# Attention units scored two at a time on the tensor engine, with the gate, softmax and value work reordered around the pairs

A Trainium2 kernel in raw Bass, reviewed for correctness before it was run.

## The reference

~~~python
import jax, jax.numpy as jnp
from jax import lax
import numpy as np
D_MODEL = 1024
BATCH = 1
SEQ = 256
DEPTH = 1
HEAD_DIM = 64
ROT_DIM = HEAD_DIM // 4
ROPE_THETA = 500000.0
N_HEADS_A = 8
MOBA_BLOCK = 256
MOBA_TOPK = 3
MOBA_CHUNK = 64
DIL_PAIRS = ((128, 1), (512, 4), (2048, 16))
HEADS_PER_GROUP_B = 4
N_HEADS_B = HEADS_PER_GROUP_B * len(DIL_PAIRS)
WIDTH_A = N_HEADS_A * HEAD_DIM
WIDTH_B = N_HEADS_B * HEAD_DIM
WIDTH_B_OUT = HEADS_PER_GROUP_B * HEAD_DIM
IN_COLS = 3 * WIDTH_A + 3 * WIDTH_B + 2 * D_MODEL
N_EXPERTS = 32
TOP_K = 4
D_FF = D_MODEL
SWIGLU_LIMIT = 7.0
SWIGLU_ALPHA = 1.702
EXPERT_BLOCK = 128
NORM_EPS = 1e-5
kernel_name = "moba_dilated_gated_moe_hybrid"
def rmsnorm(x, g):
    xf = x.astype(jnp.float32)
    y = xf * lax.rsqrt(jnp.mean(xf * xf, axis=-1, keepdims=True) + NORM_EPS)
    return (y * g.astype(jnp.float32)).astype(x.dtype)
def partial_rope(x, pos):
    half = ROT_DIM // 2
    inv = jnp.float32(ROPE_THETA) ** (-jnp.arange(half, dtype=jnp.float32) / half)
    ang = pos.astype(jnp.float32)[:, None] * inv[None, :]
    cos = jnp.cos(ang)[None, :, None, :]
    sin = jnp.sin(ang)[None, :, None, :]
    xr = x[..., :ROT_DIM].astype(jnp.float32)
    x1, x2 = xr[..., :half], xr[..., half:]
    rot = jnp.concatenate([x1 * cos - x2 * sin, x2 * cos + x1 * sin], axis=-1).astype(x.dtype)
    return jnp.concatenate([rot, x[..., ROT_DIM:]], axis=-1)
def attend(s, mask, v, eq):
    s = jnp.where(mask, s, -jnp.inf)
    m = jnp.max(s, axis=-1, keepdims=True)
    m = jnp.where(jnp.isfinite(m), m, 0.0)
    p = jnp.exp(s - m)
    l = jnp.sum(p, axis=-1, keepdims=True)
    o = jnp.einsum(eq, p, v.astype(jnp.float32)) / jnp.maximum(l, 1.0)
    lse = jnp.where(l[..., 0] > 0, m[..., 0] + jnp.log(jnp.maximum(l[..., 0], 1.0)), -jnp.inf)
    return o, lse
def moba_attention(q, k, v):
    B_, S_, H, Dh = q.shape
    nb = -(-S_ // MOBA_BLOCK)
    S_p = nb * MOBA_BLOCK
    pad = ((0, 0), (0, S_p - S_), (0, 0), (0, 0))
    q, k, v = [jnp.pad(t, pad).transpose(0, 2, 1, 3) for t in (q, k, v)]
    scale = HEAD_DIM ** -0.5
    qb = q.reshape(B_, H, nb, MOBA_BLOCK, Dh)
    kb = k.reshape(B_, H, nb, MOBA_BLOCK, Dh)
    vb = v.reshape(B_, H, nb, MOBA_BLOCK, Dh)
    s_own = jnp.einsum('bhnqd,bhnkd->bhnqk', qb, kb).astype(jnp.float32) * scale
    causal = jnp.tril(jnp.ones((MOBA_BLOCK, MOBA_BLOCK), dtype=bool))
    o_own, lse_own = attend(s_own, causal, vb, 'bhnqk,bhnkd->bhnqd')
    o_own = o_own.reshape(B_, H, S_p, Dh)
    lse_own = lse_own.reshape(B_, H, S_p)
    k_mean = jnp.mean(kb.astype(jnp.float32), axis=3)
    gate = jnp.einsum('bhsd,bhnd->bhsn', q.astype(jnp.float32), k_mean)
    q_blk = jnp.arange(S_p) // MOBA_BLOCK
    past = jnp.arange(nb)[None, :] < q_blk[:, None]
    gate = jnp.where(past, gate, -jnp.inf)
    k_sel = min(MOBA_TOPK, nb)
    g_val, g_idx = lax.top_k(gate, k_sel)
    g_ok = jnp.isfinite(g_val)
    nc = S_p // MOBA_CHUNK
    def to_chunks(t):
        return jnp.moveaxis(t.reshape(B_, H, nc, MOBA_CHUNK, *t.shape[3:]), 2, 0)
    gather_blocks = jax.vmap(jax.vmap(lambda blocks, idx: blocks[idx]))
    def past_chunk(args):
        qc, ic, okc = args
        kg = gather_blocks(kb, ic).reshape(B_, H, MOBA_CHUNK, k_sel * MOBA_BLOCK, Dh)
        vg = gather_blocks(vb, ic).reshape(B_, H, MOBA_CHUNK, k_sel * MOBA_BLOCK, Dh)
        s = jnp.einsum('bhqd,bhqnd->bhqn', qc, kg).astype(jnp.float32) * scale
        mask = jnp.repeat(okc, MOBA_BLOCK, axis=-1)
        return attend(s, mask, vg, 'bhqn,bhqnd->bhqd')
    o_past, lse_past = lax.map(past_chunk, (to_chunks(q), to_chunks(g_idx), to_chunks(g_ok)))
    o_past = jnp.moveaxis(o_past, 0, 2).reshape(B_, H, S_p, Dh)
    lse_past = jnp.moveaxis(lse_past, 0, 2).reshape(B_, H, S_p)
    lse = jnp.logaddexp(lse_own, lse_past)
    o = o_own * jnp.exp(lse_own - lse)[..., None] + o_past * jnp.exp(lse_past - lse)[..., None]
    return o.transpose(0, 2, 1, 3)[:, :S_].reshape(B_, S_, H * Dh).astype(v.dtype)
def dilated_group(q, k, v, window, dilation):
    B_, S_, Hg, Dh = q.shape
    band = window // dilation
    span = dilation * band
    S_p = -(-S_ // span) * span
    L = S_p // dilation
    nb = L // band
    scale = HEAD_DIM ** -0.5
    def to_sub(t):
        t = jnp.pad(t, ((0, 0), (0, S_p - S_), (0, 0), (0, 0)))
        t = t.reshape(B_, L, dilation, Hg, Dh).transpose(0, 2, 3, 1, 4)
        return t.reshape(B_, dilation, Hg, nb, band, Dh)
    def with_prev(t):
        prev = jnp.pad(t, ((0, 0), (0, 0), (0, 0), (1, 0), (0, 0), (0, 0)))[:, :, :, :-1]
        return jnp.concatenate([prev, t], axis=4)
    qs, ks, vs = to_sub(q), to_sub(k), to_sub(v)
    kw, vw = with_prev(ks), with_prev(vs)
    s = jnp.einsum('brhnqd,brhnkd->brhnqk', qs, kw).astype(jnp.float32) * scale
    qi = jnp.arange(band)[:, None]
    kj = jnp.arange(2 * band)[None, :]
    dist = qi + band - kj
    in_band = (dist >= 0) & (dist <= band)
    no_prev = (jnp.arange(nb) == 0)[:, None, None] & (kj < band)[None]
    mask = in_band[None] & ~no_prev
    o, lse = attend(s, mask, vw, 'brhnqk,brhnkd->brhnqd')
    o = o.reshape(B_, dilation, Hg, L, Dh).transpose(0, 3, 1, 2, 4).reshape(B_, S_p, Hg, Dh)[:, :S_]
    lse = lse.reshape(B_, dilation, Hg, L).transpose(0, 3, 1, 2).reshape(B_, S_p, Hg)[:, :S_]
    return o, lse
def dilated_attention(q, k, v):
    B_, S_ = q.shape[:2]
    outs, lses = [], []
    for g, (win, dil) in enumerate(DIL_PAIRS):
        sl = slice(g * HEADS_PER_GROUP_B, (g + 1) * HEADS_PER_GROUP_B)
        o, l = dilated_group(q[:, :, sl], k[:, :, sl], v[:, :, sl], win, dil)
        outs.append(o)
        lses.append(l)
    o = jnp.stack(outs)
    wts = jax.nn.softmax(jnp.stack(lses), axis=0)
    out = jnp.sum(wts[..., None] * o, axis=0)
    return out.reshape(B_, S_, WIDTH_B_OUT).astype(v.dtype)
def moe_ffn(h, w_router, b_router, w_gate, b_gate, w_up, b_up, w_down, b_down):
    B_, S_, D = h.shape
    T = B_ * S_
    xt = h.reshape(T, D)
    logits = (xt @ w_router).astype(jnp.float32) + b_router.astype(jnp.float32)
    top_val, top_idx = lax.top_k(logits, TOP_K)
    probs = jax.nn.softmax(top_val, axis=-1)
    n_assign = T * TOP_K
    flat_e = top_idx.reshape(-1)
    flat_tok = jnp.repeat(jnp.arange(T, dtype=jnp.int32), TOP_K)
    flat_p = probs.reshape(-1)
    order = jnp.argsort(flat_e)
    e_sorted = flat_e[order]
    counts = jnp.bincount(flat_e, length=N_EXPERTS)
    padded = (counts + EXPERT_BLOCK - 1) // EXPERT_BLOCK * EXPERT_BLOCK
    start = jnp.cumsum(counts) - counts
    pend = jnp.cumsum(padded)
    pstart = pend - padded
    dest = pstart[e_sorted] + (jnp.arange(n_assign) - start[e_sorted])
    n_rows = -(-n_assign // EXPERT_BLOCK) * EXPERT_BLOCK + N_EXPERTS * EXPERT_BLOCK
    row_tok = jnp.zeros((n_rows,), jnp.int32).at[dest].set(flat_tok[order])
    row_p = jnp.zeros((n_rows,), jnp.float32).at[dest].set(flat_p[order])
    n_blk = n_rows // EXPERT_BLOCK
    blk_expert = jnp.minimum(jnp.searchsorted(pend, jnp.arange(n_blk) * EXPERT_BLOCK, side='right'),
                             N_EXPERTS - 1)
    x_rows = xt[row_tok].reshape(n_blk, EXPERT_BLOCK, D)
    def expert_block(args):
        xb, e = args
        g = xb @ w_gate[e] + b_gate[e]
        u = xb @ w_up[e] + b_up[e]
        g = jnp.minimum(g, SWIGLU_LIMIT)
        u = jnp.clip(u, -SWIGLU_LIMIT, SWIGLU_LIMIT)
        a = g * jax.nn.sigmoid(SWIGLU_ALPHA * g) * (u + 1.0)
        return a @ w_down[e] + b_down[e]
    y_rows = lax.map(expert_block, (x_rows, blk_expert)).reshape(n_rows, D)
    y = jax.ops.segment_sum(y_rows * row_p[:, None].astype(y_rows.dtype), row_tok, num_segments=T)
    return y.reshape(B_, S_, D).astype(h.dtype)
def setup_inputs(seed: int = 0) -> dict:
    key = jax.random.key(seed)
    ks = jax.random.split(key, 20)
    f32 = jnp.float32
    nrm = lambda k, shape, s: jax.random.normal(k, shape, f32) * s
    L, D, E, F = DEPTH, D_MODEL, N_EXPERTS, D_FF
    return {
        "x": nrm(ks[0], (BATCH, SEQ, D), 1.0),
        "ln_mix_g": 1.0 + nrm(ks[1], (L, D), 0.02),
        "w_in": nrm(ks[2], (L, D, IN_COLS), D ** -0.5),
        "b_gate_a": nrm(ks[3], (L, D), 0.02),
        "b_gate_b": nrm(ks[4], (L, D), 0.02),
        "w_o_a": nrm(ks[5], (L, WIDTH_A, D), WIDTH_A ** -0.5),
        "w_o_b": nrm(ks[6], (L, WIDTH_B_OUT, D), WIDTH_B_OUT ** -0.5),
        "w_out": nrm(ks[7], (L, D, D), D ** -0.5),
        "ln_ffn_g": 1.0 + nrm(ks[8], (L, D), 0.02),
        "w_router": nrm(ks[9], (L, D, E), D ** -0.5),
        "b_router": nrm(ks[10], (L, E), 0.01),
        "w_gate": nrm(ks[11], (L, E, D, F), D ** -0.5),
        "b_gate": nrm(ks[12], (L, E, F), 0.01),
        "w_up": nrm(ks[13], (L, E, D, F), D ** -0.5),
        "b_up": nrm(ks[14], (L, E, F), 0.01),
        "w_down": nrm(ks[15], (L, E, F, D), F ** -0.5),
        "b_down": nrm(ks[16], (L, E, D), 0.01),
        "ln_final_g": 1.0 + nrm(ks[17], (D,), 0.02),
    }
def reference(x, ln_mix_g, w_in, b_gate_a, b_gate_b, w_o_a, w_o_b, w_out, ln_ffn_g,
              w_router, b_router, w_gate, b_gate, w_up, b_up, w_down, b_down, ln_final_g):
    B_, S_, _ = x.shape
    pos = jnp.arange(S_)
    splits = [WIDTH_A, 2 * WIDTH_A, 3 * WIDTH_A,
              3 * WIDTH_A + WIDTH_B, 3 * WIDTH_A + 2 * WIDTH_B, 3 * WIDTH_A + 3 * WIDTH_B,
              3 * WIDTH_A + 3 * WIDTH_B + D_MODEL]
    for l in range(DEPTH):
        h = rmsnorm(x, ln_mix_g[l])
        proj = h @ w_in[l]
        qa, ka, va, qb, kb, vb, ga, gb = jnp.split(proj, splits, axis=-1)
        heads = lambda t, n: t.reshape(B_, S_, n, HEAD_DIM)
        qa = partial_rope(heads(qa, N_HEADS_A), pos)
        ka = partial_rope(heads(ka, N_HEADS_A), pos)
        qb = partial_rope(heads(qb, N_HEADS_B), pos)
        kb = partial_rope(heads(kb, N_HEADS_B), pos)
        o_a = moba_attention(qa, ka, heads(va, N_HEADS_A))
        o_b = dilated_attention(qb, kb, heads(vb, N_HEADS_B))
        mix = (jax.nn.sigmoid(ga + b_gate_a[l]) * (o_a @ w_o_a[l])
               + jax.nn.sigmoid(gb + b_gate_b[l]) * (o_b @ w_o_b[l]))
        x = x + mix @ w_out[l]
        h = rmsnorm(x, ln_ffn_g[l])
        x = x + moe_ffn(h, w_router[l], b_router[l], w_gate[l], b_gate[l], w_up[l], b_up[l],
                        w_down[l], b_down[l])
    return rmsnorm(x, ln_final_g)
_drawn_inputs = setup_inputs
def setup_inputs(seed=0):
    import zlib
    import numpy as np
    out = dict(_drawn_inputs(seed))
    spreads = {}
    factors = {'b_gate_a': 8.0,
     'b_gate_b': 21.472,
     'b_gate': 23.994,
     'b_up': 34.946,
     'b_down': 22.798,
     'ln_final_g': 23.799,
     'ln_mix_g': 2.675,
     'b_router': 3.093}
    for name, (base, spread) in spreads.items():
        noise = np.random.default_rng([zlib.crc32(name.encode()), seed]).standard_normal(out[name].shape)
        drawn = base * np.exp(spread * noise) if base else spread * noise
        out[name] = __import__('jax').numpy.asarray(drawn.astype(out[name].dtype))
    for name, factor in factors.items():
        out[name] = (out[name] * factor).astype(out[name].dtype)
    return out
~~~

## The kernel before

This version passed the check below.

Parts that the change does not touch are left out, as marked.

~~~python
from contextlib import ExitStack
import concourse.bass as bass
from concourse import mybir
P = 128
D = 1024
KT = D // P
SEQ = 256
NB = SEQ // P
HD = 64
HEADS_A = 8
HEADS_G = 4
DILATIONS = (1, 4, 16)
BAND = 128
NG = len(DILATIONS)
WIDTH_A = HEADS_A * HD
WIDTH_B = NG * HEADS_G * HD
QKV = 3 * WIDTH_A + 3 * WIDTH_B
ROT = 16
SCALE = HD ** -0.5
EPS = 1e-5
E = 32
TOP_K = 4
SLOTS = 64
MAX_OVER = SEQ * TOP_K // (SLOTS + 1)
PIECES = 6
RING = 9
RUN = 4
PARTS = 4
LIMIT = 7.0
ALPHA = 1.702
FAR = 4096.0
HIDE = -1.0e30
# ... lines 33 to 36 left out
ALU = mybir.AluOpType
ACT = mybir.ActivationFunctionType
AX = mybir.AxisListType
CHUNK = 512
QK_CHUNKS = {0: 0, 1: 4, 3: 8, 4: 12, 5: 16}
V_CHUNKS = {2: (0, 512), 6: (512, 512), 7: (1024, 256)}
GATE_CHUNK0 = 8
N_CHUNKS = 12
CHUNK_COL = [0, 512, 1024, 1536, 2048, 2560, 3072, 3584, 3840, 4352, 4864, 5376]
QA, KA, QB, KB = 0, 4, 8, 14
C_ID, C_TRI, C_ONE, C_IOTA, C_EID, C_COS, C_SIN, C_PAIR = 0, 128, 256, 384, 448, 449, 481, 513
N_CONST = 577
MASK_A = [(0, 128), (128, 256)]
MASK_B = [(384, 384), (768, 768)]
N_MASK = 1536
# ... lines 52 to 78 left out
def layer(nc, x, ln_mix_g, w_in, b_gate_a, b_gate_b, w_o_a, w_o_b, w_out, ln_ffn_g, w_router, b_router,
          w_gate, b_gate, w_up, b_up, w_down, b_down, ln_final_g, consts, masks, out):
    ctx = ExitStack()
    def sb(name, shape, dt=F32):
        return ctx.enter_context(nc.sbuf_tensor(name, shape, dt))
    def sem(name):
        return ctx.enter_context(nc.semaphore(name))
    with ctx:
# ... lines 87 to 167 left out
        ps = ctx.enter_context(nc.psum_tensor("ps", [P, 8, 512], F32))
        G, U, X, DN, Y = 0, 1, 2, 3, 4
        PROJ = ((0, 1), (4, 5))
        MIX = (0, 1, 6, 7)
# ... lines 172 to 177 left out
        ld_mix, ld_cst, ld_msk, ld_rows, ld_small = sem("ld_mix"), sem("ld_cst"), sem("ld_msk"), sem("ld_rows"), sem("ld_small")
        ld_first = [sem(f"ld_first{q}") for q in range(PARTS)]
        ld_chunk = [sem(f"ld_chunk{s}") for s in range(4)]
        ld_wo, ld_wout, ld_gfin, ld_bdn = sem("ld_wo"), sem("ld_wout"), sem("ld_gfin"), sem("ld_bdn")
# ... lines 182 to 189 left out
        x_turned, h_ready, h_lo_ready = sem("x_turned"), sem("h_ready"), sem("h_lo_ready")
        hi_ready, lo_ready = sem("hi_ready"), sem("lo_ready")
        proj_done, proj_read = sem("proj_done"), sem("proj_read")
        rot_step, rotated = sem("rot_step"), sem("rotated")
        qk_turned, qk_ready = sem("qk_turned"), sem("qk_ready")
        scored, soft_step, row_max, exp_done, probs_ready = sem("scored"), sem("soft_step"), sem("row_max"), sem("exp_done"), sem("probs_ready")
        p_turned, p_ready = sem("p_turned"), sem("p_ready")
        pv_done, o_ready = sem("pv_done"), sem("o_ready")
        gate_done, gate_read = sem("gate_done"), sem("gate_read")
        gates_ready = sem("gates_ready")
        mix_step, mix_ready = sem("mix_step"), sem("mix_ready")
# ... lines 201 to 224 left out
        units = [("a", h, None) for h in range(HEADS_A)]
        units += [("b", 2 * q + j, b) for q in range(HEADS_G // 2) for b in range(NB) for j in range(2)]
        N_UNITS = len(units)
        def unit_rows(u):
            kind, h, b = units[u]
            if kind == "a":
                return [(0, 0, 128, MASK_A[0][0]), (1, 128, 256, MASK_A[1][0])]
            return [(b, 0, MASK_B[b][1], MASK_B[b][0])]
        def unit_blocks(u):
            kind, h, b = units[u]
            if kind == "a":
                return [(0, 0, 0, HD * h, True, True), (1, 128, 0, HD * h, True, False),
                        (1, 256, 1, HD * h, False, True)]
            last = NG * (b + 1) - 1
            return [(b, P * (g * (b + 1) + kb), kb, WIDTH_A + HD * (HEADS_G * g + h),
                     g == 0 and kb == 0, g * (b + 1) + kb == last) for g in range(NG) for kb in range(b + 1)]
        def unit_out(u):
            kind, h, b = units[u]
            return (h // 2 if kind == "a" else 4 + h // 2), h % 2
        def width(u):
            return len(unit_blocks(u)) * P
        def parts_after(u):
            return [(GATE_CHUNK0 + 1 + u // 4, q) for q in ((0,), (1,), (2, 3), ())[u % 4]]
        n_soft = [sum(len(unit_rows(v)) for v in range(u)) for u in range(N_UNITS + 1)]
        tile_end = [0, 1, 2, 3, 5, 7]
        block = ctx.enter_context(nc.Block())
        @block.sync
        def _(sp):
# ... lines 253 to 262 left out
            sp.dma_start(cst[:], consts).then_inc(ld_cst, 16)
            for q in range(PARTS):
                sp.dma_start(slots[0][:, 2 * q:2 * q + 2, :], win_v[:, 2 * q:2 * q + 2, 0:CHUNK]).then_inc(ld_first[q], 16)
            sp.dma_start(xs[:, 1, :], x_v[1]).then_inc(ld_x[1], 16)
            for c in range(1, 4):
                chunk(c)
            for r in range(1, 3):
                sp.dma_start(rows[8 * r:8 * r + 8, :], row_v[r]).then_inc(ld_rows, 16)
            sp.dma_start(rows_f[:], ln_ffn_g[0].rearrange("(j c) -> j c", c=RUN * P)).then_inc(ld_rows, 16)
            chunk(4)
            sp.dma_start(msk, masks).then_inc(ld_msk, 16)
            for part in range(2):
                for h in range(2):
                    at = 2 * E * part + E * h
                    sp.dma_start(bias_raw[at:at + E, 0, :], b_gate[0][:, 512 * h:512 * h + 512]).then_inc(ld_bias, 16)
                    sp.dma_start(bias_raw[at:at + E, 1, :], b_up[0][:, 512 * h:512 * h + 512]).then_inc(ld_bias, 16)
            sp.dma_start(w_rt[:].rearrange("p (j r) e -> p j r e", r=RUN), w_router[0].rearrange("(j p r) e -> p j r e", p=P, r=RUN))\
              .then_inc(ld_small, 16)
            sp.dma_start(b_rt[:], b_router.broadcast_to([P, E])).then_inc(ld_small, 16)
            for c in range(5, N_CHUNKS):
                chunk(c)
            sp.wait_ge(gate_done, 8)
            sp.dma_start(woa, w_o_a[0].rearrange("(k p) n -> p k n", p=P)).then_inc(ld_wo, 16)
            sp.dma_start(wob, w_o_b[0].rearrange("(k p) n -> p k n", p=P)).then_inc(ld_wo, 16)
            for h in range(2):
                sp.wait_ge(gate_done, 12 + 4 * h)
                sp.dma_start(wo[:, 4 * h:4 * h + 4, :], w_out[0].rearrange("(k p) n -> p k n", p=P)[:, 4 * h:4 * h + 4, :])\
                  .then_inc(ld_wout, 16)
            sp.wait_ge(scored, N_UNITS)
            sp.wait_ge(row_max, n_soft[N_UNITS])
            piece(0, 0)
            sp.wait_ge(pv_done, N_UNITS // 2)
            piece(1, 0)
            for h in range(2):
                sp.dma_start(b_dn[h], b_down[0][:, 512 * h:512 * h + 512]).then_inc(ld_bdn, 16)
            sp.wait_ge(oproj_done, KT)
            for n in range(2, 6):
                piece(n, 0)
            for n in range(6, 8):
                sp.wait_ge(wo_used, 2 * (n - 5))
                piece(n, 1)
            sp.dma_start(g_fin, ln_final_g.rearrange("(a d) -> a d", a=1).broadcast_to([P, D])).then_inc(ld_gfin, 16)
            sp.wait_ge(logit_done, NB)
            piece(8, 1)
            for n in range(RING, E * PIECES):
                sp.wait_ge(pieces_used, n - RING + 1)
                piece(n, n // PIECES)
            sp.wait_ge(over_ready, 1)
            count = sp.value_load(over_i[0:1, 16:17], min_val=0, max_val=MAX_OVER)
            with sp.If(count > 0):
                with sp.Fori(0, count) as k:
                    e = sp.value_load(over_i[0:1, bass.ds(k, 1)], min_val=0, max_val=E - 1)
                    for q in range(PIECES):
                        sp.wait_ge(pieces_used, (k + E - 1) * PIECES + q + 1)
                        piece(E * PIECES + q, e)
            for b in range(NB):
# ... lines 319 to 331 left out
        def _(act):
            act.dma_start(rows[0:8, :], row_v[0]).then_inc(ld_mix, 16)
            def split_hi(c, q):
                n = V_CHUNKS[c][1] if c in V_CHUNKS else CHUNK
                act.activation(w_hi[:, c % 2, 2 * q:2 * q + 2, 0:n], slots[c % 4][:, 2 * q:2 * q + 2, 0:n], ACT.Copy)\
                   .then_inc(hi_ready, 1)
            def chunk_loaded(c):
                if c == N_CHUNKS:
# ... lines 340 to 342 left out
            def split_hi_chunk(c):
                chunk_loaded(c)
                for q in range(PARTS):
                    split_hi(c, q)
            for q in range(PARTS):
                act.wait_ge(ld_first[q], 16)
                split_hi(0, q)
# ... lines 350 to 353 left out
            for c in range(8):
                for b in range(NB):
                    act.wait_ge(proj_done, NB * c + b + 1)
                    if c in QK_CHUNKS:
                        if qk_seen >= 2:
                            act.wait_ge(qk_turned, qk_seen - 1)
                        act.activation(stage[b], ps[:, PROJ[c % 2][b], :], ACT.Copy).then_inc(proj_read, 1)
                        qk_seen += 1
                    else:
                        at, n = V_CHUNKS[c]
                        act.activation(v_tok[:, b, at:at + n], ps[:, PROJ[c % 2][b], 0:n], ACT.Copy).then_inc(proj_read, 1)
                if c + 2 <= GATE_CHUNK0:
                    split_hi_chunk(c + 2)
            def evac_gate(t):
                act.wait_ge(gate_done, t + 1)
                act.activation(gates[:, t // 8, t % 8, :], ps[:, t % 2, 0:SEQ], ACT.Identity,
                               bias=cols[:, 8 + t:9 + t]).then_inc(gate_read, 1)
            def exps(u):
                for n, (b, at, w, _m) in enumerate(unit_rows(u)):
                    s = n_soft[u] + n
                    act.wait_ge(row_max, s + 1)
                    act.activation(probs[u % 2][:, at:at + w], masked[u % 2][:, at:at + w], ACT.Exp,
                                   bias=stat[:, 20 + (s % 4):21 + (s % 4)], scale=SCALE,
                                   accum_out=stat[:, 24 + (s % 4):25 + (s % 4)]).then_inc(exp_done, 1)
# ... lines 378 to 385 left out
            tiles_out = 0
            for u in range(N_UNITS):
                if u >= 2:
                    act.wait_ge(p_turned, u - 1)
                exps(u)
                evac_gate(u)
                for c, q in parts_after(u):
                    if q == 0:
                        chunk_loaded(c)
                        act.wait_ge(gate_done, 4 * (c - GATE_CHUNK0 - 1))
                    split_hi(c, q)
                while tiles_out < len(tile_end) and 2 * tile_end[tiles_out] + 2 <= u - 1:
                    evac_o(tiles_out)
                    tiles_out += 1
            def split_o(t0, t1):
                act.wait_ge(o_ready, t1)
                act.activation(o_hi[:, t0:t1, :], o_t[:, t0:t1, :], ACT.Copy).then_inc(o_hi_ready, 1)
            act.wait_ge(gate_done, 16)
            split_o(0, 5)
            split_hi(N_CHUNKS + 1, 0)
            split_hi(N_CHUNKS + 1, 1)
            evac_o(5)
            split_o(5, 6)
            act.wait_ge(gate_read, 16)
            for v in (gates[:, :, 0:2, :], gates[:, :, 2:KT, :]):
                act.activation(v, v, ACT.Sigmoid).then_inc(gates_ready, 1)
# ... lines 412 to 434 left out
            def pair(i, first=False, last=False):
                for side in range(2):
                    n = i * 2 + side
                    item_sigmoid(n)
                    if not (last and side):
                        gathered_out(n + 1)
                    if side == 0 and not first:
                        turned_selection(i)
                    if last and side:
                        turned_selection(E // 2, bank=X)
                    turned_activation(n)
# ... lines 446 to 448 left out
            act.activation(prob_t, ps[0:E, DN, 0:SEQ], ACT.Copy).then_inc(prob_t_ready, 1)
            pair(0, first=True)
            for i in range(1, E // 2 - 1):
                pair(i)
            pair(E // 2 - 1, last=True)
            act.wait_ge(over_ready, 1)
            count = act.value_load(over_i[0:1, 16:17], min_val=0, max_val=MAX_OVER)
# ... lines 456 to 470 left out
        def _(pe):
            def turn(out_ap, in_ap):
                n = in_ap.shape[0]
                return pe.transpose(out_ap, in_ap, ident[0:n, 0:n])
            pe.wait_ge(ld_cst, 16)
            pe.wait_ge(ld_mix, 16)
# ... lines 477 to 494 left out
            def lo_by_hi(c, b, bank, n, last=False):
                pe.wait_ge(h_lo_ready, 2 * (b + 1))
                for k in range(KT):
                    mm = pe.matmul(ps[:, bank, 0:n], h_lo[:, b, k, :], w_hi[:, c % 2, k, 0:n],
                                   start=False, stop=(last and k == KT - 1))
                return mm
            def hi_by_lo(c, b, bank, n, last=False):
                for k in range(KT):
                    if k % 2 == 0:
                        pe.wait_ge(lo_ready, PARTS * c + k // 2 + 1)
                    mm = pe.matmul(ps[:, bank, 0:n], h_hi[:, b, k, :], w_lo[:, c % 4, k, 0:n],
                                   start=False, stop=(last and k == KT - 1))
                return mm
            for c in range(8):
                if c == 7:
# ... lines 510 to 512 left out
                    for r in range(RUN):
                        mm = turn(ps[:, 7, 24 + 2 * r:26 + 2 * r], every_fourth(rows_f, r))
                    mm.then_inc(rows_turned, 1)
                n = V_CHUNKS[c][1] if c in V_CHUNKS else CHUNK
                for b in range(NB):
                    bank = PROJ[c % 2][b]
                    if c == 0 and b == 0:
                        turn_input(0)
                    if c >= 2:
                        pe.wait_ge(proj_read, NB * (c - 2) + b + 1)
                    for k in range(KT):
                        if k % 4 == 0:
                            pe.wait_ge(h_ready, 2 * b + k // 4 + 1)
                        if k % 2 == 0:
                            pe.wait_ge(hi_ready, PARTS * c + k // 2 + 1)
                        pe.matmul(ps[:, bank, 0:n], h_hi[:, b, k, :], w_hi[:, c % 2, k, 0:n], start=(k == 0), stop=False)
                    if b == 0:
                        lo_by_hi(c, b, bank, n)
                        if c == 0:
                            turn_input(1)
                        mm = hi_by_lo(c, b, bank, n, last=True)
                    else:
                        hi_by_lo(c, b, bank, n)
                        mm = lo_by_hi(c, b, bank, n, last=True)
                    mm.then_inc(proj_done, 1)
                if c >= 1 and (c - 1) in QK_CHUNKS:
                    turn_qk(c - 1)
            def scores(u):
                kind, h, b = units[u]
                base = 2 + 2 * (u % 2)
                if u >= 2:
                    pe.wait_ge(p_ready, u - 1)
                elif u == 1:
                    pe.wait_ge(proj_read, NB * 8)
                if kind == "a":
                    r = HD * (h % 2)
                    q, k = qk_t[r:r + HD, QA + h // 2, :], qk_t[r:r + HD, KA + h // 2, :]
                    pe.matmul(ps[:, base, 0:128], q[:, 0:128], k[:, 0:128], start=True, stop=True)
                    mm = pe.matmul(ps[:, base, 128:384], q[:, 128:256], k[:, 0:256], start=True, stop=True)
                else:
                    keys = P * (b + 1)
                    for g in range(NG):
                        hh = HEADS_G * g + h
                        r = HD * (hh % 2)
                        q, k = qk_t[r:r + HD, QB + hh // 2, :], qk_t[r:r + HD, KB + hh // 2, :]
                        at = g * keys
                        mm = pe.matmul(ps[:, base + at // 512, at % 512:at % 512 + keys], q[:, P * b:P * b + P],
                                       k[:, 0:keys], start=True, stop=True)
                mm.then_inc(scored, 1)
            def gate_tile(t):
                c = GATE_CHUNK0 + t // 4
                if t % 4 == 0:
                    pe.wait_ge(hi_ready, PARTS * (c + 1))
                    pe.wait_ge(lo_ready, PARTS * (c + 1))
                if t >= 2:
                    pe.wait_ge(gate_read, t - 1)
                elif t == 0:
                    pe.wait_ge(proj_read, NB * 7)
                cut = slice(P * (t % 4), P * (t % 4) + P)
                for k in range(KT):
                    pe.matmul(ps[:, t % 2, 0:SEQ], w_hi[:, c % 2, k, cut], h_hi[:, :, k, :], start=(k == 0), stop=False)
                    pe.matmul(ps[:, t % 2, 0:SEQ], w_hi[:, c % 2, k, cut], h_lo[:, :, k, :], start=False, stop=False)
                    mm = pe.matmul(ps[:, t % 2, 0:SEQ], w_lo[:, c % 4, k, cut], h_hi[:, :, k, :],
                                   start=False, stop=(k == KT - 1))
                mm.then_inc(gate_done, 1)
            def turn_probs(u):
                base = 2 + 2 * (u % 2)
                pe.wait_ge(probs_ready, n_soft[u + 1])
                for (_b, at, _k, _v, _f, _l) in unit_blocks(u):
                    mm = turn(ps[:, base + at // 512, at % 512:at % 512 + P], probs[u % 2][:, at:at + P])
                mm.then_inc(p_turned, 1)
            def weigh_values(q):
                t = unit_out(2 * q)[0]
                pe.wait_ge(p_ready, 2 * q + 2)
                if t >= 2:
                    pe.wait_ge(o_ready, t - 1)
                for n in range(len(unit_blocks(2 * q))):
                    for u in (2 * q, 2 * q + 1):
                        (b, at, kb, v, first, last) = unit_blocks(u)[n]
                        half = unit_out(u)[1]
                        mm = pe.matmul(ps[HD * half:HD * half + HD, 6 + t % 2, P * b:P * b + P],
                                       v_tok[:, kb, v:v + HD], p_t[u % 2][:, at:at + P], start=first, stop=last,
                                       skip_group_check=True)
                mm.then_inc(pv_done, 1)
            pe.wait_ge(qk_ready, 10)
            pe.wait_ge(cols_ready, 2)
            scores(0)
            for u in range(N_UNITS):
                gate_tile(u)
                if u + 1 < N_UNITS:
                    scores(u + 1)
                turn_probs(u)
                if u >= 2 and u % 2 == 0:
                    weigh_values(u // 2 - 1)
            weigh_values(N_UNITS // 2 - 1)
            def mixer_product(m, tiles, columns):
                for k in tiles:
                    pe.matmul(ps[:, MIX[m % 4], columns], wo_hi[:, k, P * m:P * m + P], o_hi[:, k, :],
                              start=(k == tiles[0]), stop=False)
                    pe.matmul(ps[:, MIX[m % 4], columns], wo_hi[:, k, P * m:P * m + P], o_lo[:, k, :], start=False, stop=False)
                    mm = pe.matmul(ps[:, MIX[m % 4], columns], wo_lo[:, k, P * m:P * m + P], o_hi[:, k, :],
                                   start=False, stop=(k == tiles[-1]))
                return mm
            def mixer_a(m):
                if m < 2:
                    pe.wait_ge(gate_read, 15 + m)
                elif m >= 4:
                    pe.wait_ge(mix_ready, m - 3)
                mixer_product(m, range(0, 4), slice(0, SEQ))
            pe.wait_ge(lo_ready, PARTS * (N_CHUNKS + 1))
            pe.wait_ge(o_lo_ready, 1)
            mixer_a(0)
            for m in range(KT):
                if m == 1:
                    pe.wait_ge(o_ready, 6)
                if m + 1 < KT:
                    mixer_a(m + 1)
                if m == 0:
                    pe.wait_ge(lo_ready, PARTS * (N_CHUNKS + 1) + 2)
                    pe.wait_ge(o_lo_ready, 2)
                mixer_product(m, range(4, 6), slice(SEQ, 2 * SEQ)).then_inc(oproj_done, 1)
            pe.wait_ge(ld_wout, 32)
            def out_product(b, h, ks=range(KT)):
                for k in ks:
                    if b == 0 and h == 0:
                        pe.wait_ge(mix_ready, k + 1)
                    mm = pe.matmul(ps[:, 2 + 2 * b + h, :], mix_t[:, k, P * b:P * b + P],
                                   wo[:, k, 512 * h:512 * h + 512], start=(k == 0), stop=(k == KT - 1))
                    if (b, h) == (1, 1) and k % 2:
                        mm.then_inc(wo_used, 1)
                if k == KT - 1 and (b, h) != (1, 1):
                    mm.then_inc(wout_done, 1)
            def turn_residual(b, h):
# ... lines 646 to 650 left out
                mm.then_inc(x_turned, 1)
            def logits_of(b, ks=range(KT)):
                for k in ks:
                    if k % 4 == 0:
                        pe.wait_ge(h_ready, 4 + 2 * b + k // 4 + 1)
# ... lines 656 to 674 left out
            pe.wait_ge(chosen_ready, 1)
            pe.matmul(ps[:, X, 0:E], tri, chosen[:, 0, :], start=True, stop=True)
            pe.matmul(ps[:, X, E:2 * E], ones, chosen[:, 0, :], start=True, stop=False)
            pe.wait_ge(chosen_ready, 2)
            pe.matmul(ps[:, X, E:2 * E], tri, chosen[:, 1, :], start=False, stop=True).then_inc(pos_done, 1)
            for b in range(NB):
                mm = pe.matmul(ps[0:E, G, 0:1], chosen[:, b, :], ones[:, 0:1], start=(b == 0), stop=(b == NB - 1))
            mm.then_inc(count_done, 1)
            def gather(n):
                pe.wait_ge(sel_ready, n + 1)
                for b in range(NB):
                    for h in range(2):
                        mm = pe.matmul(ps[SLOTS * h:SLOTS * h + SLOTS, X, :], sel[:, b, :],
                                       xs[:, b, 512 * h:512 * h + 512], start=(b == 0), stop=(b == NB - 1),
                                       skip_group_check=True)
                mm.then_inc(gathered, 1)
            def turn_rows(bank, rows_ap):
                for j in range(4):
                    mm = turn(ps[:, bank, P * j:P * j + P], every_fourth(rows_ap, j))
                return mm
            def turn_gathered(n):
                pe.wait_ge(x_rows_ready, n + 1)
                turn_rows(X, x_rows).then_inc(xg_turned, 1)
            def turn_activation(n):
                pe.wait_ge(act_ready, n + 1)
                turn_rows(G, a_rows).then_inc(a_turned, 1)
            def product(m, e, bank, lhs, bias=True, again=None):
                if bias:
                    if m == 0:
                        pe.wait_ge(pick_ready, e + 1)
                    pe.matmul(ps[:, bank, :], pick_bias[:], bias_tab[:, m, :], start=True, stop=False, skip_group_check=True)
                    if m == 0:
                        pe.wait_ge(xg_ready, e + 1)
                for j in range(2):
                    n = (E if again is not None else e) * PIECES + 2 * m + j
                    pe.wait_ge(ld_ring[n % RING], (n // RING + 1 if again is None else again + (n // RING + 1)) * 16)
                    for r in range(RUN):
                        k = RUN * j + r
                        for h in range(2):
                            mm = pe.matmul(ps[SLOTS * h:SLOTS * h + SLOTS, bank, :], lhs[:, k, :],
                                           ring[n % RING][:, r, 512 * h:512 * h + 512],
                                           start=(k == 0 and not bias), stop=(k == KT - 1), skip_group_check=True)
                    mm.then_inc(pieces_used, 1)
            def down(n, again=None):
# ... lines 719 to 741 left out
            pe.wait_ge(prob_t_ready, 1)
            pe.matmul(ps[0:E, DN, 0:1], tri[0:E, 0:E], tab[:, 32:33], start=True, stop=True).then_inc(ostart_done, 1)
            def pair(i, first=False, last=False):
                for side in range(2):
# ... lines 746 to 752 left out
                    if side == 0 and first:
                        pe.wait_ge(tab_ready, 1)
                        pe.matmul(ps[:, DN, 0:33], ones[0:E, :], tab[:, 0:33], start=True, stop=True).then_inc(tab_done, 1)
                    if not (last and side):
                        turn_gathered(n + 1)
# ... lines 758 to 775 left out
            for i in range(1, E // 2 - 1):
                pair(i)
            pair(E // 2 - 1, last=True)
            pe.wait_ge(y_ready, 2 * E)
            combine(E // 2, P, y_bufs[(E // 2 - 1) % 2])
# ... lines 781 to 794 left out
        def _(dve):
# ... lines 796 to 811 left out
            def spread(col, n):
                return col.rearrange("p (k a) -> p k a", a=1).broadcast_to([P, n[0], n[1]])
            def input_out(b):
                for h in range(2):
# ... lines 816 to 825 left out
            def split_lo(c, q):
                n = V_CHUNKS[c][1] if c in V_CHUNKS else CHUNK
                dve.wait_ge(hi_ready, PARTS * c + q + 1)
                dve.tensor_tensor(w_lo[:, c % 4, 2 * q:2 * q + 2, 0:n], slots[c % 4][:, 2 * q:2 * q + 2, 0:n],
                                  w_hi[:, c % 2, 2 * q:2 * q + 2, 0:n], ALU.subtract).then_inc(lo_ready, 1)
            input_out(0)
            split_lo(0, 0)
# ... lines 833 to 842 left out
            def qk_out(c):
                nonlocal turned_out
                t0 = QK_CHUNKS[c]
                for b in range(NB):
                    dve.wait_ge(qk_turned, turned_out + 1)
                    dve.tensor_copy(qk_t[:, t0:t0 + 4, P * b:P * b + P],
                                    ps[:, 2 + b, :].rearrange("p (k t) -> p k t", t=P)).then_inc(qk_ready, 1)
                    turned_out += 1
            for c in range(8):
                for q in range(PARTS):
                    split_lo(c + 1, q)
                if c == 7:
# ... lines 855 to 858 left out
                if c in QK_CHUNKS:
                    for b in range(NB):
                        dve.wait_ge(proj_read, NB * c + b + 1)
                        s = stage[b].rearrange("p (h d) -> p h d", d=HD)
                        ra = rot_a.rearrange("p (h d) -> p h d", d=ROT)
                        rb = rot_b.rearrange("p (h d) -> p h d", d=ROT)
                        cos = cst[:, C_COS + ROT * b:C_COS + ROT * b + ROT].rearrange("p (a d) -> p a d", a=1)
                        sin = cst[:, C_SIN + ROT * b:C_SIN + ROT * b + ROT].rearrange("p (a d) -> p a d", a=1)
                        if steps:
                            dve.wait_ge(rotated, seen)
                        dve.tensor_tensor(ra, s[:, :, 0:ROT], cos.broadcast_to([P, 8, ROT]), ALU.mult).then_inc(rot_step, 1)
                        dve.tensor_tensor(rb[:, :, 0:8], s[:, :, 8:16], sin[:, :, 0:8].broadcast_to([P, 8, 8]), ALU.mult)\
                           .then_inc(rot_step, 1)
                        dve.tensor_tensor(rb[:, :, 8:16], s[:, :, 0:8], sin[:, :, 8:16].broadcast_to([P, 8, 8]), ALU.mult)\
                           .then_inc(rot_step, 1)
                        steps += 3
                        dve.wait_ge(rot_step, steps)
                        dve.tensor_tensor(s[:, :, 0:ROT], ra, rb, ALU.add).then_inc(rotated, 1)
                        seen += 1
                if c >= 1 and (c - 1) in QK_CHUNKS:
                    qk_out(c - 1)
            dve.wait_ge(ld_msk, 16)
            dve.wait_ge(qk_turned, 10)
            soft_steps = 0
            def row_maxima(u):
                nonlocal soft_steps
                base = 2 + 2 * (u % 2)
                flat = ps[:, base:base + 2, :].rearrange("p a c -> p (a c)")
                dve.wait_ge(scored, u + 1)
                if u >= 2:
                    dve.wait_ge(exp_done, n_soft[u - 1])
                for n, (b, at, w, mk) in enumerate(unit_rows(u)):
                    s = n_soft[u] + n
                    dve.tensor_tensor_reduce(masked[u % 2][:, at:at + w], flat[:, at:at + w], msk[:, mk:mk + w],
                                             1.0, HIDE, ALU.add, ALU.max, stat[:, 28 + n:29 + n]).then_inc(soft_step, 1)
                    soft_steps += 1
                    dve.wait_ge(soft_step, soft_steps)
                    if s >= 4:
                        dve.wait_ge(exp_done, s - 3)
                    dve.tensor_scalar(stat[:, 20 + (s % 4):21 + (s % 4)], stat[:, 28 + n:29 + n], -SCALE, None, ALU.mult)\
                       .then_inc(row_max, 1)
            def divide(u):
                nonlocal soft_steps
                for n, (b, at, w, _m) in enumerate(unit_rows(u)):
                    s = n_soft[u] + n
                    dve.wait_ge(exp_done, s + 1)
                    dve.reciprocal(stat[:, 34 + (s % 4):35 + (s % 4)], stat[:, 24 + (s % 4):25 + (s % 4)]).then_inc(soft_step, 1)
                    soft_steps += 1
                    dve.wait_ge(soft_step, soft_steps)
                    pr = probs[u % 2][:, at:at + w]
                    dve.tensor_scalar(pr, pr, stat[:, 34 + (s % 4):35 + (s % 4)], None, ALU.mult).then_inc(probs_ready, 1)
            def probs_out(u):
                base = 2 + 2 * (u % 2)
                w = width(u)
                dve.wait_ge(p_turned, u + 1)
                if u >= 2:
                    dve.wait_ge(pv_done, u // 2)
                dve.tensor_copy(p_t[u % 2][:, 0:w], ps[:, base:base + 2, :].rearrange("p a c -> p (a c)")[:, 0:w])\
                   .then_inc(p_ready, 1)
            dve.wait_ge(bias_hi_ready, 1)
            dve.tensor_tensor(bias_tab[2 * E:P], bias_raw[2 * E:P], bias_hi[2 * E:P], ALU.subtract).then_inc(bias_lo_ready, 1)
            row_maxima(0)
            for u in range(N_UNITS):
                divide(u)
                if u + 1 < N_UNITS:
                    row_maxima(u + 1)
                for c, q in parts_after(u):
                    split_lo(c, q)
                probs_out(u)
            def split_o(n, t0, t1):
                dve.wait_ge(o_hi_ready, n)
                dve.tensor_tensor(o_lo[:, t0:t1, :], o_t[:, t0:t1, :], o_hi[:, t0:t1, :], ALU.subtract)\
                   .then_inc(o_lo_ready, 1)
            dve.wait_ge(gate_done, 16)
            split_o(1, 0, 5)
            split_lo(N_CHUNKS + 1, 0)
            split_lo(N_CHUNKS + 1, 1)
            split_o(2, 5, 6)
            for m in range(KT):
                dve.wait_ge(gates_ready, 1 if m < 2 else 2)
                dve.wait_ge(oproj_done, m + 1)
                ta, tb = work[:, 512 * (m % 2):512 * (m % 2) + 256], work[:, 512 * (m % 2) + 256:512 * (m % 2) + 512]
                dve.tensor_tensor(ta, ps[:, MIX[m % 4], 0:SEQ], gates[:, 0, m, :], ALU.mult).then_inc(mix_step, 1)
                dve.tensor_tensor(tb, ps[:, MIX[m % 4], SEQ:2 * SEQ], gates[:, 1, m, :], ALU.mult).then_inc(mix_step, 1)
                dve.wait_ge(mix_step, 2 * m + 2)
                dve.tensor_tensor(mix_t[:, m, :], ta, tb, ALU.add).then_inc(mix_ready, 1)
            dve.wait_ge(mix_ready, KT)
            rt = 0
            def step(ins):
                nonlocal rt
                rt += 1
                ins.then_inc(rt_step, 1)
                dve.wait_ge(rt_step, rt)
            def residual(b, h):
                q = slice(512 * h, 512 * h + 512)
                if (b, h) == (1, 1):
                    dve.wait_ge(wo_used, KT // 2)
# ... lines 956 to 1019 left out
            def at_expert(tab_ap, e):
                return tab_ap[:, :, bass.ds(e, 1)].broadcast_to([P, NB, SLOTS])
            def select(n, e, slot_ids=iota_b):
                dve.tensor_tensor(sel, slot_ids, at_expert(pos, e), ALU.is_equal).then_inc(sel_step, 1)
                dve.wait_ge(sel_step, n + 1)
                dve.tensor_tensor(sel, sel, rstd_b, ALU.mult).then_inc(sel_ready, 1)
            def select_p(steps, side, e, slot_ids=iota_b):
                half = sel_p[:, :, SLOTS * side:SLOTS * side + SLOTS]
                dve.tensor_tensor(half, slot_ids, at_expert(pos, e), ALU.is_equal).then_inc(selp_step, 1)
                dve.wait_ge(selp_step, steps)
                return dve.tensor_tensor(half, half, at_expert(prob, e), ALU.mult)
            def select_pair(i):
                for side in range(2):
# ... lines 1033 to 1128 left out
_INS = ["x", "ln_mix_g", "w_in", "b_gate_a", "b_gate_b", "w_o_a", "w_o_b", "w_out", "ln_ffn_g", "w_router", "b_router",
        "w_gate", "b_gate", "w_up", "b_up", "w_down", "b_down", "ln_final_g"]
def kernel(**inputs):
# ... lines 1132 to 1139 left out
    for name, a in given.items():
        arrays[f"in_{name}_dram"] = a
        args.append(nc.dram_tensor(f"in_{name}_dram", a.shape, _mybir.dt.from_np(a.dtype), kind="ExternalInput").ap())
    out = nc.dram_tensor("out_dram", (1, SEQ, D), _mybir.dt.float32, kind="ExternalOutput").ap()
# ... lines 1144 to 1147 left out
~~~

## The change

Each even/odd pair of heads keeps its q and k on partitions 0-63 and 64-127, so the change issues the score matmuls of the two units alternately and lets them share the systolic array as two row tiles. `scored` now counts pairs. A gate tile is cut after three k-steps so that part of it covers the wait before the next pair's scores and the rest covers the row maxima. The vector engine takes both row maxima of a pair before it divides the first unit.

~~~diff
--- before.py
+++ after.py
@@ -287,9 +287,9 @@
             for h in range(2):
                 sp.wait_ge(gate_done, 12 + 4 * h)
                 sp.dma_start(wo[:, 4 * h:4 * h + 4, :], w_out[0].rearrange("(k p) n -> p k n", p=P)[:, 4 * h:4 * h + 4, :])\
                   .then_inc(ld_wout, 16)
-            sp.wait_ge(scored, N_UNITS)
+            sp.wait_ge(scored, N_UNITS // 2)
             sp.wait_ge(row_max, n_soft[N_UNITS])
             piece(0, 0)
             sp.wait_ge(pv_done, N_UNITS // 2)
             piece(1, 0)
@@ -536,46 +536,52 @@
                         mm = lo_by_hi(c, b, bank, n, last=True)
                     mm.then_inc(proj_done, 1)
                 if c >= 1 and (c - 1) in QK_CHUNKS:
                     turn_qk(c - 1)
-            def scores(u):
+            def score_parts(u):
                 kind, h, b = units[u]
                 base = 2 + 2 * (u % 2)
-                if u >= 2:
-                    pe.wait_ge(p_ready, u - 1)
-                elif u == 1:
-                    pe.wait_ge(proj_read, NB * 8)
                 if kind == "a":
                     r = HD * (h % 2)
                     q, k = qk_t[r:r + HD, QA + h // 2, :], qk_t[r:r + HD, KA + h // 2, :]
-                    pe.matmul(ps[:, base, 0:128], q[:, 0:128], k[:, 0:128], start=True, stop=True)
-                    mm = pe.matmul(ps[:, base, 128:384], q[:, 128:256], k[:, 0:256], start=True, stop=True)
+                    return [(ps[:, base, 0:128], q[:, 0:128], k[:, 0:128]),
+                            (ps[:, base, 128:384], q[:, 128:256], k[:, 0:256])]
+                keys = P * (b + 1)
+                parts = []
+                for g in range(NG):
+                    hh = HEADS_G * g + h
+                    r = HD * (hh % 2)
+                    q, k = qk_t[r:r + HD, QB + hh // 2, :], qk_t[r:r + HD, KB + hh // 2, :]
+                    at = g * keys
+                    parts.append((ps[:, base + at // 512, at % 512:at % 512 + keys], q[:, P * b:P * b + P], k[:, 0:keys]))
+                return parts
+            def scores(q):
+                if q >= 1:
+                    pe.wait_ge(p_ready, 2 * q)
                 else:
-                    keys = P * (b + 1)
-                    for g in range(NG):
-                        hh = HEADS_G * g + h
-                        r = HD * (hh % 2)
-                        q, k = qk_t[r:r + HD, QB + hh // 2, :], qk_t[r:r + HD, KB + hh // 2, :]
-                        at = g * keys
-                        mm = pe.matmul(ps[:, base + at // 512, at % 512:at % 512 + keys], q[:, P * b:P * b + P],
-                                       k[:, 0:keys], start=True, stop=True)
+                    pe.wait_ge(proj_read, NB * 8)
+                for even, odd in zip(score_parts(2 * q), score_parts(2 * q + 1)):
+                    for out_ap, lhs, rhs in (even, odd):
+                        mm = pe.matmul(out_ap, lhs, rhs, start=True, stop=True)
                 mm.then_inc(scored, 1)
-            def gate_tile(t):
+            def gate_tile(t, ks=range(KT)):
                 c = GATE_CHUNK0 + t // 4
-                if t % 4 == 0:
-                    pe.wait_ge(hi_ready, PARTS * (c + 1))
-                    pe.wait_ge(lo_ready, PARTS * (c + 1))
-                if t >= 2:
-                    pe.wait_ge(gate_read, t - 1)
-                elif t == 0:
-                    pe.wait_ge(proj_read, NB * 7)
+                if ks[0] == 0:
+                    if t % 4 == 0:
+                        pe.wait_ge(hi_ready, PARTS * (c + 1))
+                        pe.wait_ge(lo_ready, PARTS * (c + 1))
+                    if t >= 2:
+                        pe.wait_ge(gate_read, t - 1)
+                    elif t == 0:
+                        pe.wait_ge(proj_read, NB * 7)
                 cut = slice(P * (t % 4), P * (t % 4) + P)
-                for k in range(KT):
+                for k in ks:
                     pe.matmul(ps[:, t % 2, 0:SEQ], w_hi[:, c % 2, k, cut], h_hi[:, :, k, :], start=(k == 0), stop=False)
                     pe.matmul(ps[:, t % 2, 0:SEQ], w_hi[:, c % 2, k, cut], h_lo[:, :, k, :], start=False, stop=False)
                     mm = pe.matmul(ps[:, t % 2, 0:SEQ], w_lo[:, c % 4, k, cut], h_hi[:, :, k, :],
                                    start=False, stop=(k == KT - 1))
-                mm.then_inc(gate_done, 1)
+                if ks[-1] == KT - 1:
+                    mm.then_inc(gate_done, 1)
             def turn_probs(u):
                 base = 2 + 2 * (u % 2)
                 pe.wait_ge(probs_ready, n_soft[u + 1])
                 for (_b, at, _k, _v, _f, _l) in unit_blocks(u):
@@ -596,15 +602,19 @@
                 mm.then_inc(pv_done, 1)
             pe.wait_ge(qk_ready, 10)
             pe.wait_ge(cols_ready, 2)
             scores(0)
-            for u in range(N_UNITS):
-                gate_tile(u)
-                if u + 1 < N_UNITS:
-                    scores(u + 1)
-                turn_probs(u)
-                if u >= 2 and u % 2 == 0:
-                    weigh_values(u // 2 - 1)
+            gate_tile(0)
+            for q in range(N_UNITS // 2):
+                if q >= 1:
+                    weigh_values(q - 1)
+                turn_probs(2 * q)
+                gate_tile(2 * q + 1)
+                turn_probs(2 * q + 1)
+                if q + 1 < N_UNITS // 2:
+                    gate_tile(2 * q + 2, range(0, 3))
+                    scores(q + 1)
+                    gate_tile(2 * q + 2, range(3, KT))
             weigh_values(N_UNITS // 2 - 1)
             def mixer_product(m, tiles, columns):
                 for k in tiles:
                     pe.matmul(ps[:, MIX[m % 4], columns], wo_hi[:, k, P * m:P * m + P], o_hi[:, k, :],
@@ -883,11 +893,13 @@
             def row_maxima(u):
                 nonlocal soft_steps
                 base = 2 + 2 * (u % 2)
                 flat = ps[:, base:base + 2, :].rearrange("p a c -> p (a c)")
-                dve.wait_ge(scored, u + 1)
+                dve.wait_ge(scored, u // 2 + 1)
                 if u >= 2:
                     dve.wait_ge(exp_done, n_soft[u - 1])
+                if u >= 1:
+                    dve.wait_ge(row_max, n_soft[u])
                 for n, (b, at, w, mk) in enumerate(unit_rows(u)):
                     s = n_soft[u] + n
                     dve.tensor_tensor_reduce(masked[u % 2][:, at:at + w], flat[:, at:at + w], msk[:, mk:mk + w],
                                              1.0, HIDE, ALU.add, ALU.max, stat[:, 28 + n:29 + n]).then_inc(soft_step, 1)
@@ -918,14 +930,16 @@
             dve.wait_ge(bias_hi_ready, 1)
             dve.tensor_tensor(bias_tab[2 * E:P], bias_raw[2 * E:P], bias_hi[2 * E:P], ALU.subtract).then_inc(bias_lo_ready, 1)
             row_maxima(0)
             for u in range(N_UNITS):
+                if u % 2 == 0:
+                    row_maxima(u + 1)
                 divide(u)
-                if u + 1 < N_UNITS:
-                    row_maxima(u + 1)
                 for c, q in parts_after(u):
                     split_lo(c, q)
                 probs_out(u)
+                if u % 2 == 1 and u + 1 < N_UNITS:
+                    row_maxima(u + 1)
             def split_o(n, t0, t1):
                 dve.wait_ge(o_hi_ready, n)
                 dve.tensor_tensor(o_lo[:, t0:t1, :], o_t[:, t0:t1, :], o_hi[:, t0:t1, :], ALU.subtract)\
                    .then_inc(o_lo_ready, 1)
~~~

## The check

The check is the build for the chip, then a run in the instruction-level simulator with its race detector on. The run must end, and the outputs must be finite and agree with the reference within bounds. The ways it can end:

A. it passes
B. a data race: two accesses to the same memory (SBUF, PSUM or DRAM) that nothing orders, a PSUM bank conflict among them
C. a semaphore race: a wait that different increments can meet, or an increment or clear that is not ordered with a wait and can change what the wait sees
D. deadlock or hang: instructions wait on each other for ever, whether the build finds the cycle, the simulator stops, or the run times out
E. NaN or inf turns up in an output or on the way
F. wrong values: finite, but they differ from the reference by more than the check allows
G. a read of memory that was never written or still holds another tile's data, or an access out of bounds
H. the build refuses the kernel: no space, an operand or instruction that the hardware rules do not allow, or a check of the builder such as low-precision accumulation
I. the chip stops the program with an error

## The review, before the run

There are 16 units in 8 pairs. `n_soft` runs 0, 2, ..., 16 over the "a" units, then 17..24.

**Counts of `scored`.** `scores(q)` runs for q = 0..7 and increments once each, for a total of 8. The vector engine waits for `u // 2 + 1`, at most 8. The sync engine waits for `N_UNITS // 2` = 8. The increment sits on the odd unit's last matmul. The Trainium skill's TensorE page says matmuls finish in program order even across tiles, so the even unit is covered too.

**PSUM banks 2-5.**
- Even units use banks 2/3 and odd units 4/5. The alternating row tiles therefore never write one bank together, including b=1, where the third group goes to bank 3 or 5.
- `scores(0)` now writes bank 4 at once. It waits `proj_read` 16, the wait the old `scores(1)` had, and `qk_ready` 10 frees banks 2/3.
- Later pairs wait `p_ready, 2 * q`, so both units of the previous pair have been copied out by `probs_out`.
- `turn_probs(u)` overwrites the scores only after `probs_ready`. That follows `exp_done`, which follows unit u's `row_max`.

**Banks 0/1.** The gate order is still 0, 1, 2, ..., 15. `gate_tile(2q+2, range(0, 3))` takes the waits and the start flag. `range(3, KT)` carries the stop and the single `gate_done`. The scores issued between the halves use other banks, so the open group keeps its bits.

**Scratch in `stat` (least trust).** `row_maxima(2q+1)` now directly follows `row_maxima(2q)`, without the `exp_done` wait in `divide` that used to separate them.
- Columns 28/29 are rewritten while the previous unit's `tensor_scalar` may still be reading them. The new `dve.wait_ge(row_max, n_soft[u])` closes this.
- Columns 20-23: unit 2q uses s%4 = 0,1 and unit 2q+1 uses 2,3 in "a". Reuse waits `exp_done, s - 3`.
- Columns 24-27: `exps(2q+1)` may now run before `divide(2q)`, but the columns differ. Reuse two units later waits `p_turned, u - 1`.
- Columns 34-37 are ordered by the same chain through `p_turned` and `exp_done`.

**`masked`, `probs`, `p_t`.** `masked[u%2]` waits `exp_done, n_soft[u - 1]`, which covers unit u-2. `probs` waits `p_turned`. `p_t` waits `pv_done, u // 2`.

**Deadlock, traced over one pair.**
- `turn_probs(0)` needs `probs_ready` 2. The vector engine reaches `divide(0)` after `row_maxima(1)`, which needs only `scored` 1 and `row_max` 2.
- `probs_out(1)` needs `p_turned` 2, and the `split_lo(9, 1)` before it needs `hi_ready` 38. ScalarE gives that after `gate_done` 2, and `gate_tile(1)` precedes `turn_probs(1)`.
- `scores(1)` needs `p_ready` 2, and `row_maxima(2)` is placed after `probs_out(1)`.
- `gate_tile(4)` needs `hi_ready` and `lo_ready` 40, both produced in unit 2's work, before the pair ends.
- `probs_out(2q)` needs `pv_done` q. `weigh_values(q-1)` is now issued before `turn_probs(2q)`.
- `weigh_values(6)` needs `o_ready` 4, from `evac_o(3)` at ScalarE's unit 9. That needs only `pv_done` 4, given in PE trip 4.
- The in-row wait of an odd unit, `s - 3`, reaches only exps of units up to u-2, which are already divided.

No cycle found.

**Weights DMA into the ring.** `piece(0, 0)` comes after `gate_done` 16, all scores and `row_max` 24. `gate_tile(15)` follows `turn_probs(14)`, so `exps(14)` is finished as well. Taking the maxima earlier does not weaken that point, even where buffers share space.

**Weight slots.** ScalarE still waits `gate_done` 4, 8, 12 before refilling `w_hi`. `split_lo` follows through `hi_ready`.

**Shapes and numerics.** Both lists in each `zip` have equal length (2 or 3), operands are the same slices, and no sum changes order.

What stays open is the omitted code: another wait on `scored`, or a buffer alias that relied on the old order.

A 0.89, B 0.04, C 0.01, D 0.03, E 0.005, F 0.01, G 0.005, H 0.01, I 0.00

Forecast: A.

## The result

The version passed the check. It also gave the right result on a Trainium2 chip.

## An earlier try

An earlier version of this change failed with a data race:

~~~text
RaceCondition: Single-core race (core 0)
WRITE(stat) without proper synchronization with prior op READ(stat) which is DVE instruction #215, but this WRITE is only synchronized with DVE instructions through #214.
Prior Instruction I-5782 : DVE TensorScalarPtr wait:S[exp_done]>=13 out=[dt.float32@stat_set+20:[[64, 128], [1, 1]]] in=[dt.float32@stat_set+28:[[64, 128], [1, 1]], -0.125] op0=AluOpType.mult reverse0=False op1=AluOpType.bypass reverse1=False apply_transpose=False is_tensor_scalar_addr=False is_scalar_tensor_tensor=False is_tensor_tensor_scan=False negate_second_output=False  update:S[row_max]++1
Current Instruction I-5785 : DVE TENSOR_TENSOR_REDUCE_ADD_MAX wait:S[exp_done]>=16 out=[dt.float32@work_set+2304:[[4608, 128], [1, 384]], dt.float32@stat_set+28:[[64, 128], [1, 1]]] in=[dt.float32@ps_set+2048:[[4096, 128], [1, 384]], dt.float32@attn_set+5504:[[6656, 128], [1, 384]], -1000000000000000000000000000000, 1] isa_opcode=174 verify=True op_name=TENSOR_TENSOR_REDUCE_ADD_MAX rd1_en=True subdim=0 shape=CustomDveShape.TTSS imm2=0.0 row=2 perf_max=0 stateful=False 
~~~

From that version to this one:

~~~diff
--- before.py
+++ after.py
@@ -891,18 +891,20 @@
             dve.wait_ge(qk_turned, 10)
             soft_steps = 0
             def row_maxima(u):
                 nonlocal soft_steps
                 base = 2 + 2 * (u % 2)
                 flat = ps[:, base:base + 2, :].rearrange("p a c -> p (a c)")
                 dve.wait_ge(scored, u // 2 + 1)
                 if u >= 2:
                     dve.wait_ge(exp_done, n_soft[u - 1])
+                if u >= 1:
+                    dve.wait_ge(row_max, n_soft[u])
                 for n, (b, at, w, mk) in enumerate(unit_rows(u)):
                     s = n_soft[u] + n
                     dve.tensor_tensor_reduce(masked[u % 2][:, at:at + w], flat[:, at:at + w], msk[:, mk:mk + w],
                                              1.0, HIDE, ALU.add, ALU.max, stat[:, 28 + n:29 + n]).then_inc(soft_step, 1)
                     soft_steps += 1
                     dve.wait_ge(soft_step, soft_steps)
                     if s >= 4:
                         dve.wait_ge(exp_done, s - 3)
                     dve.tensor_scalar(stat[:, 20 + (s % 4):21 + (s % 4)], stat[:, 28 + n:29 + n], -SCALE, None, ALU.mult)\
~~~

## Which parts matter

Each of these was run through the same check:

- the change without its part at lines 291 to 291 (from `sp.wait_ge(scored, N_UNITS)`) of the kernel before: deadlocked ("DeadlockException: Deadlock detected! / simulate(): machine quiescent with 58 timeline(s) still parked — deadlock: /   core 0 I-109: parked on SemWait { wait: SyncWait { sync_type: semaphore, id: 152, ant_name: Some("scored"), wait_mode: sem_ge_imm, wait_value: Some(16), wait_reg: None }, receive_overhead_ns: 0 }")
- the change without its part at lines 887 to 890 (from `dve.wait_ge(scored, u + 1)`) of the kernel before: deadlocked ("DeadlockException: Deadlock detected! / simulate(): machine quiescent with 62 timeline(s) still parked — deadlock: /   core 0 I-102: parked on SemWait { wait: SyncWait { sync_type: semaphore, id: 161, ant_name: Some("gate_done"), wait_mode: sem_ge_imm, wait_value: Some(8), wait_reg: None }, receive_overhead_ns: 0 }")

## Why

**The `stat` columns, decided by the earlier try.** Without `dve.wait_ge(row_max, n_soft[u])`, the run failed on column 28.

- The prior read waits `exp_done` at 13. By `dve.wait_ge(exp_done, s - 3)` that is s = 16, which is unit 8, the first "b" unit.
- The racing write waits `exp_done` at 16, which is `n_soft[8]`, and reads PSUM from element 2048, which is bank 4. Both fit unit 9.
- "b" units have one row each, so `row_maxima(8)` ends with the `tensor_scalar` reading column 28, and `row_maxima(9)` begins by writing that column.
- Before the change, `divide(u)` stood between the two. Its wait on `exp_done` follows ScalarE's wait on `row_max`, so the read was finished.
- In "a" units, the second row's wait on `soft_step` already comes after the read of column 28, and the next unit's first-row wait comes after the read of column 29. That fits the detector's "only synchronized with DVE instructions through #214" and the absence of a report for units 1, 3, 5 and 7.

The new wait asks for exactly the `row_max` increments of all earlier units. They come from earlier instructions of the same queue, so it cannot deadlock.

**The count of `scored`, decided by the two left-out runs.** `scores(q)` increments once per pair, eight times in all.

- With the sync engine still at `sp.wait_ge(scored, N_UNITS)`, the wait asks for 16 and the printed code raises `scored` no further than 8. The tool shows that wait parked at 16.
- With the vector engine still at `dve.wait_ge(scored, u + 1)`, its code order is `row_maxima(0)`, `row_maxima(1)`, `divide(0)`. TensorE's order is `scores(0)`, `gate_tile(0)`, `turn_probs(0)`, then later `scores(1)`. `row_maxima(1)` waits for a second `scored`, which only `scores(1)` raises. TensorE is held at `turn_probs(0)`, which waits for `probs_ready` from `divide(0)`, behind the parked wait.
- The reported wait on `gate_done` at 8 matches `sp.wait_ge(gate_done, 8)`. Seven instructions separate it from the wait on `scored`: itself, two loads, then a wait and a load twice. That is the distance from I-102 to I-109. It is a downstream victim of the cycle.

The second run, going by its line range, also lacked the new `row_max` wait. The cycle does not depend on that wait.

**Order of the value products (not run).** `probs_out(2q)` waits `pv_done` at q, and the q-th increment comes from `weigh_values(q - 1)`. That call now precedes `turn_probs(2 * q)`. Had it come after `turn_probs(2 * q + 1)`, TensorE would have waited for `divide(2q+1)`. That stands behind `probs_out(2q)` on the vector engine, so the two would have waited on each other.

**PSUM banks (slips not run).** `base = 2 + 2 * (u % 2)` gives even units banks 2/3 and odd units banks 4/5. The head's parity, which equals the unit's, picks partitions 0-63 or 64-127, so the two row tiles of a pair never write one bank together. `pe.wait_ge(p_ready, 2 * q)` lets both units of the previous pair be copied out first. A wait at `2 * q - 1` would leave the odd unit's copy unordered against the new scores.

**The split gate tile.** The first part carries the waits and the start flag, and the second carries the stop and the single `gate_done`. The scores between them use other banks.

**Not settled.** No run isolates the `p_ready` wait, the split tile or the moved `weigh_values`. No timing is shown, so the gain from pairing is open. The omitted lines rest on the pass and the chip result alone.

## On a chip

The version also gave the right result on a Trainium2 chip, so agreement there is shown, though neither the number of runs nor any speed is. The Trainium skill's page "PSUM — Partial Sum Buffer" says row tiles that write one bank and quadrant together raise an error or give silently wrong sums. That they stay apart here rests on the bank numbers in the code.

## The review in hindsight

The forecast was right. The deciding step was to name `stat` as the place of least trust and see that `row_maxima(2q+1)` now runs "without the `exp_done` wait in `divide` that used to separate them". It then tied the safety to `dve.wait_ge(row_max, n_soft[u])`. The earlier try failed exactly there, on column 28.

The count of eight increments of `scored` against both waits was also right, and both left-out runs confirm it.

One statement is too broad: "Columns 28/29 are rewritten while the previous unit's `tensor_scalar` may still be reading them." In "a" units a `soft_step` wait already lies between each read and the next write of that column: the second row's for column 28, the next unit's first row's for column 29. Only the odd, single-row "b" units needed the new line, and only for column 28; before an even one, `divide` still stands between. Listing the operations and waits of two adjacent units for each kind would have shown this, and that unit 9 is the first exposed. It does not change the verdict.

## What to carry to other kernels

When a change moves two calls of a routine next to each other, list the scratch columns both use and ask what stood between them: here a wait inside `divide` had been ordering a read before a rewrite on the same engine. Check each kind of trip separately, because two-row units were covered by an inner wait and one-row units were not. When a semaphore starts to count pairs instead of units, find every wait on it on every engine; here each of the two left at the old count deadlocked.
